# A change to a kernel

A Trainium2 kernel in raw Bass. Each change is traced through the code before it is run; then its result is given, and at the end why.

## The inputs

From the reference program:

~~~python
D_MODEL = 1024
BATCH = 1
SEQ = 256
DEPTH = 2
CHUNK = 64
D_PLE = 256
N_EVEN = (DEPTH + 1) // 2
N_ODD = DEPTH // 2
D_FF = 2816
A_HEADS = 8
A_KV_HEADS = 2
A_GROUP = A_HEADS // A_KV_HEADS
A_HEAD_DIM = 64
A_WIDTH = A_HEADS * A_HEAD_DIM
A_KV_WIDTH = A_KV_HEADS * A_HEAD_DIM
A_WINDOW = 128
A_PREV_CHUNKS = A_WINDOW // CHUNK
B_WIDTH = 512
B_BLOCKS = 8
B_BLOCK = B_WIDTH // B_BLOCKS
B_CONV = 4
RG_C = 8.0
AB_PROJ = A_WIDTH + 2 * A_KV_WIDTH + 2 * B_WIDTH
C_HEADS = 8
C_HEAD_DIM = 128
C_WIDTH = C_HEADS * C_HEAD_DIM
C_CONV = 4
C_PROJ = 4 * C_WIDTH + 2 * C_HEADS
DN_ALPHA = (2.0 * DEPTH) ** 0.25
DN_BETA = (8.0 * DEPTH) ** -0.25
LN_EPS = 1e-5
NORM_EPS = 1e-6
NEG = -1e30
GRID_W = 64
CTX_LEN = 256
HEAD_DIM = 64
A_GROUP_2 = A_HEADS // A_KV_HEADS
B_HEADS = 8
NA_ROWS = 8
NA_COLS = 16
Q_BLOCK = 128
ROPE_THETA = 10000.0
MLA_HEADS = 16
MLA_Q_LORA = 768
MLA_KV_LORA = 256
MLA_NOPE_DIM = 64
MLA_ROPE_DIM = 32
MLA_V_DIM = 64
CONV_WIDTH = 3
N_MOD = 6
EPS = 1e-6
def setup_inputs(seed=0):
    out = dict(first_inputs(seed))
    for name, value in second_inputs(seed + 1).items():
        if name != "x":
            out[name + "_2"] = value
    return out
def setup_inputs(seed=0):
    import zlib
    import numpy as np
    out = dict(_drawn_inputs(seed))
    spreads = {}
    factors = {'ple_bg': 8.0,
     'a_sinks': 8.0,
     'b_conv_b': 5.25,
     'b_ba': 8.0,
     'b_bx': 8.0,
     'c_norm_g': 8.0,
     'ctx_2': 5.83,
     'l0_q_gain_2': 8.0,
     'l0_k_gain_2': 8.0,
     'l0_rpb_2': 27.446,
     'l0_ln1_b_2': 2.795,
     'l0_conv_b_2': 8.0,
     'l0_ln2_b_2': 2.795,
     'l1_cq_gain_2': 8.0,
     'l1_ckv_gain_2': 8.0,
     'l1_w_uq_2': 5.629,
     'l1_ln1_b_2': 2.929,
     'l1_conv_b_2': 36.611,
     'l1_ln2_b_2': 2.867}
    for name, (base, spread) in spreads.items():
        noise = np.random.default_rng([zlib.crc32(name.encode()), seed]).standard_normal(out[name].shape)
        drawn = base * np.exp(spread * noise) if base else spread * noise
        out[name] = jnp.asarray(drawn.astype(out[name].dtype))
    for name, factor in factors.items():
        out[name] = (out[name] * factor).astype(out[name].dtype)
    return out
~~~

## The kernel

This version passes the check below. Parts that the changes do not touch are left out, as marked.

~~~python
from contextlib import ExitStack
import numpy as np
import concourse.bass as bass
from concourse import mybir
F32 = mybir.dt.float32
F32R = mybir.dt.float32r
ACT = mybir.ActivationFunctionType
ALU = mybir.AluOpType
AX = mybir.AxisListType
P = 128
D = 1024
KC = D // P
T = 256
F = 2816
NT = F // P
NPAIR = NT // 2
CH = 64
SLOT = 2048
# ... lines 19 to 52 left out
N_PCOL = _n
# ... lines 54 to 62 left out
RING = 5
# ... lines 64 to 79 left out
LOADS = []
# ... lines 81 to 84 left out
TILES = []
# ... lines 86 to 177 left out
NB = 6
# ... lines 179 to 195 left out
LN_GB = {name: (f"ln_g{k // 3}{k % 3}", f"ln_b{k // 3}{k % 3}") for k, name in enumerate(LN_TO_PARTS[0:6])}
# ... lines 197 to 209 left out
        self.sem, self.names, self.done = sem, list(names), 0
# ... lines 211 to 218 left out
def build_program(nc, wstream, params, consts, xin, cin, pin, wab, crow, out):
    with ExitStack() as top:
        pe, act, dve, pool, sp = nc.tensor, nc.scalar, nc.vector, nc.gpsimd, nc.sync
        sem = lambda name: top.enter_context(nc.semaphore(name))
# ... lines 223 to 239 left out
        X, H = put("X", [2, KC, T], over=("XH", 0)), put("H", [2, KC, T], over=("XH", 16384))
        xc = put("xc", [2, KC, 2, T], F32R, ("XH", 0))
        xc_whole = put("xc_whole", [2, KC, 2, T], over=("XH", 0))
        Z = put("Z", [2, KC, T])
        big = put("big", [17408])
        wh = put("wh", [NB, KC, P], F32R, ("big", 0))
        wl = put("wl", [NB, KC, P], F32R, ("big", 24576))
# ... lines 247 to 252 left out
        PV = put("PV", [N_PCOL])
# ... lines 254 to 268 left out
        ps = top.enter_context(nc.psum_tensor("ps", [P, 8, 512], F32))
        def const(name):
            return CN[:, CCOL[name]:CCOL[name] + dict(CONSTS)[name]]
        def pcol(name, i=0, n=1):
            return PV[:, PCOL[name] + i:PCOL[name] + i + n]
        ident, mean, ones = const("ident"), const("mean"), const("ones")
        xs2, xo = (put(n, [KC, 2, T], F32R, ("XH", at)) for n, at in (("xs2", 16384), ("xo", 0)))
        flat = lambda buf, k: buf[:, 2 * k:2 * k + 2, :].rearrange("p a n -> p (a n)")
# ... lines 277 to 279 left out
        in_params, in_x0, in_consts, in_p, in_ctx, in_wab, out_done = (
            sem(n) for n in ("in_params", "in_x_first", "in_consts", "in_p", "in_ctx", "in_wab", "out_done"))
        in_x = [in_x0] + [sem(f"in_x_pair{q}") for q in (1, 2, 3)]
        slot_loaded = [sem(f"slot_loaded{i}") for i in range(RING)]
        high_part, low_part = sem("high_part_done"), sem("low_part_done")
        proj_done, raw_done = sem("proj_tile_done"), sem("raw_tile_done")
        gate_up_done, down_done = sem("gate_up_done"), sem("down_done")
# ... lines 287 to 293 stand in the diff
        z_scaled, z_done, x_done = sem("z_scaled"), sem("z_done"), sem("x_done")
        mean_done, centred, squared, var_done = (sem(n) for n in ("mean_done", "centred", "squared", "var_done"))
        ln_done, rstd_done, z_normed, eps_set = (sem(n) for n in ("ln_done", "rstd_done", "z_normed", "eps_set"))
        z_paired_pool = sem("z_paired_by_pool")
        z_paired, squares_paired, down_bank = sem("z_paired"), sem("squares_paired"), sem("down_bank_done")
# ... lines 299 to 314 left out
        signal = {"wl": low_part, "pj": proj_done, "gu": gate_up_done, "dn": down_done, "ada": ada_done,
# ... lines 316 to 324 left out
        def slot(n):
            return ring[:, n % RING, :]
        def loaded(n):
            return slot_loaded[n % RING], 16 * (n // RING + 1)
        def tile_of(i):
            n, down, half = TILES[i]
            if down:
                return slot(n).rearrange("p (j c m) -> p j c m", j=2, m=P)[:, half, :, :]
            return slot(n).rearrange("p (c m) -> p c m", c=KC)[:, :, half * P:(half + 1) * P]
# ... lines 334 to 362 stand in the diff
        def dve_xlow(name, src):
            k = 4 * XSPLITS.index(name)
            for q in range(4):
                c = slice(2 * q, 2 * q + 2)
                dve.wait_ge(x_high, k + q + 1)
                dve.tensor_tensor(xs[:, c, 1, :], src[:, c, :], xs[:, c, 0, :].bitcast(F32),
                                  ALU.subtract).then_inc(x_low, 1)
        def x_split(name):
            return x_low, 4 * (XSPLITS.index(name) + 1)
        def pe_tile(i, b, parts=None, x=xs):
            w = BUF[i]
            pe.wait_ge(low_part, i + 1)
            for c in range(KC):
                if parts is not None and c % 2 == 0:
                    pe.wait_ge(x_low, parts + c // 2 + 1)
                pe.matmul(row(b), wh[:, w, c, :], x[:, c, 0, :], start=(c == 0), stop=False)
                pe.matmul(row(b), wl[:, w, c, :], x[:, c, 0, :], start=False, stop=False)
                mm = pe.matmul(row(b), wh[:, w, c, :], x[:, c, 1, :], start=False, stop=(c == KC - 1))
            mm.then_inc(proj_done, 1)
        def pe_wait_high(parts, c, normed=None):
            if normed is not None and c % 2 == 0:
                pe.wait_ge(x_even, 4 * LN_TO_PARTS.index(normed) + c // 2 + 1)
            elif c % 2 == (normed is not None):
                pe.wait_ge(x_high, parts + c // 2 + 1)
        def pe_three_tiles(i, banks, parts, x=xs, normed=None, third=None):
            def with_high(k, c):
                w = BUF[i + k]
                pe.matmul(row(banks[k]), wh[:, w, c, :], x[:, c, 0, :], start=(c == 0), stop=False)
                pe.matmul(row(banks[k]), wl[:, w, c, :], x[:, c, 0, :], start=False, stop=False)
            def with_low(k, c):
                mm = pe.matmul(row(banks[k]), wh[:, BUF[i + k], c, :], x[:, c, 1, :], start=False, stop=(c == KC - 1))
                if c == KC - 1:
                    mm.then_inc(proj_done, 1)
            pe.wait_ge(low_part, i + 2)
# ... lines 397 to 400 left out
            pe.wait_ge(low_part, i + 3)
# ... lines 402 to 405 left out
            for c in range(KC):
                if c % 2 == 0:
                    pe.wait_ge(x_low, parts + c // 2 + 1)
# ... lines 409 to 412 left out
        def x_parts(name):
            return 4 * XSPLITS.index(name)
# ... lines 415 to 417 left out
        def act_cond(j):
            act.dma_start(cond[j][:, :], crow[:, j, :]).then_inc(in_cond[j], 16)
        def act_cond_silu(j, load):
            act.wait_ge(in_cond[j], 16 * load)
            act.activation(cond[j][:, :], cond[j][:, :], ACT.Silu).then_inc(cond_ready[j], 1)
# ... lines 423 to 426 left out
        def dve_ada_both(f, n):
# ... lines 428 to 432 left out
            if n % 2 == 0:
                dve.wait_ge(*loaded(ADA_AT[a]))
# ... lines 435 to 439 left out
        def dve_ada_x(k, u):
            a = 4 * len(ADA_PAIRS) + 2 * k + (u > 0)
            block = 16 + 3 * k + u
            if u == 1:
                dve.wait_ge(*loaded(ADA_AT[a]))
# ... lines 445 to 537 left out
        def dve_centre(name, q):
# ... lines 539 to 541 left out
            dve.tensor_tensor(z, z, spread(row(ln_banks(name)[0])), ALU.subtract).then_inc(centred, 1)
# ... lines 543 to 554 left out
        def dve_less_mean(name, q):
# ... lines 556 to 561 left out
            dve.tensor_tensor(z, z, spread(row(ln_banks(name)[0])), ALU.subtract).then_inc(less_mean, 1)
# ... lines 563 to 570 left out
        def dve_low_of_gained(name, q):
            dve.wait_ge(x_high, x_parts(X_AFTER[name]) + q + 1)
            dve.wait_ge(z_gained, 8 * LNS.index(name) + 2 * q + 2)
            for c in (2 * q, 2 * q + 1):
                low = dve.scalar_tensor_tensor(xs[:, c, 1, :], Z[:, 0, c, :], pcol(LN_GB[name][1], c),
                                               xs[:, c, 0, :].bitcast(F32), ALU.add, ALU.subtract)
            low.then_inc(x_low, 1)
        def dve_modulated_low(name, q):
# ... lines 579 to 584 left out
            dve.wait_ge(x_high, x_parts(X_AFTER[name]) + q + 1)
            dve.wait_ge(low_whole, 8 * k + 2 * q + 2)
            c = slice(2 * q, 2 * q + 2)
            dve.tensor_tensor(x_target(name, 1, c), x_whole(name, c), x_target(name, 0, c).bitcast(F32),
                              ALU.subtract).then_inc(x_low, 1)
        def dve_layer_norm(name, ahead=()):
# ... lines 591 to 609 left out
        def dve_moments(name):
# ... lines 611 to 614 left out
            dve.tensor_tensor(lnv[:, 0:T], row(ln_banks(name)[1]), rstd[:, 0:T], ALU.subtract).then_inc(var_ready, 1)
# ... lines 616 to 651 left out
        def act_x_high(name, c):
# ... lines 653 to 659 left out
            if c % 2:
                h.then_inc(x_high, 1)
# ... lines 662 to 689 left out
        def act_token_norm(name):
# ... lines 691 to 701 left out
            for c in range(KC):
# ... lines 703 to 706 left out
                h.then_inc(x_high if c % 2 else x_even, 1)
        def dve_token_norm(name):
# ... lines 709 to 718 left out
            def high_half(j):
                dve.tensor_scalar(tok_z[:, j, 2 * T:4 * T], ps[:, 2 * j + 1, :], tok_mv[:, j, 0:1], tok_rs[:, j, :],
                                  ALU.subtract, ALU.mult).then_inc(tok_high_half, 1)
# ... lines 722 to 731 left out
            for q in range(4):
                dve.wait_ge(x_high, x_parts(X_AFTER[name]) + q + 1)
# ... lines 734 to 738 left out
                dve.tensor_tensor(xs[:, c, 1, :], X[:, 0, c, :], xs[:, c, 0, :].bitcast(F32), ALU.subtract).then_inc(x_low, 1)
# ... lines 740 to 746 left out
        def act_scale(name, halves=slice(0, 1)):
            if name in X_AFTER.values():
                act.wait_ge(x_high, x_parts(name) + 4)
            act.activation(Z[:, halves, :, :], X[:, halves, :, :], ACT.Copy, scale=ALPHA).then_inc(z_scaled, 1)
        def act_residual_of_gained(name, c0, c1):
            act.wait_ge(*x_split(name))
            act.wait_ge(x_high, x_parts(name) + 4)
# ... lines 754 to 758 left out
        def act_residual(name, c0=0, c1=KC):
            n, j = LN_COLS.index(name[0:4]), ln_half(name)
            if name in X_AFTER:
                act.wait_ge(*x_split(X_AFTER[name]))
                act.wait_ge(x_high, x_parts(X_AFTER[name]) + 4)
            else:
                act.wait_ge(h_made, KC)
            for c in range(c0, c1):
                z = act.activation(Z[:, j, c, :], Z[:, j, c, :], ACT.Identity, scale=ln_res[:, n, 0, c:c + 1],
# ... lines 768 to 781 left out
        def pe_ffn(f, name, normed=None):
            i0, x = TILE0[name], xs2 if name == "ffn1_1" else xs
            def three(out, wi, x_hi, x_lo, c, start):
                w = BUF[wi]
                pe.matmul(out, wh[:, w, c, :], x_hi, start=start, stop=False, skip_group_check=True)
                pe.matmul(out, wl[:, w, c, :], x_hi, start=False, stop=False, skip_group_check=True)
                return pe.matmul(out, wh[:, w, c, :], x_lo, start=False, stop=True, skip_group_check=True)
            def gate_up(t, parts=range(2)):
                for k in parts:
                    pe.wait_ge(low_part, i0 + 3 * t + k + 1)
                    for c in range(KC):
# ... lines 793 to 809 stand in the diff
                    out, w = outs[k][0], BUF[i0 + outs[k][1]]
                    pe.matmul(out, wh[:, w, c, :], x[:, c, 0, :], start=(c == 0 and k != 1), stop=False,
                              skip_group_check=True)
                    pe.matmul(out, wl[:, w, c, :], x[:, c, 0, :], start=False, stop=False, skip_group_check=True)
                def with_low(k, c):
                    return pe.matmul(outs[k][0], wh[:, BUF[i0 + outs[k][1]], c, :], x[:, c, 1, :], start=False, stop=True,
                                     skip_group_check=True)
                pe.wait_ge(low_part, i0 + 2)
                for c in range(KC):
                    pe_wait_high(x_parts(name), c, normed)
                    with_high(0, c)
                    with_high(1, c)
                pe.wait_ge(low_part, i0 + 4)
                for c in range(KC):
                    with_high(2, c)
                for c in range(KC):
                    if c % 2 == 0:
                        pe.wait_ge(x_low, x_parts(name) + c // 2 + 1)
                    with_low(0, c)
                    mm = with_low(1, c)
                mm.then_inc(gate_up_done, 1)
                for c in range(KC):
                    with_low(2, c)
            def residual_of_tokens():
# ... lines 834 to 837 left out
                r = Z if f in (1, 3) else X
# ... lines 839 to 842 left out
            def down_of_tokens(t):
                i = i0 + 3 * t + 2
                pe.wait_ge(low_part, i + 1)
# ... lines 846 to 850 left out
                for j in range(2):
                    h_hi, h_lo = hh[:, t % 2, j * P:(j + 1) * P], hl[:, t % 2, j * P:(j + 1) * P]
                    for h in range(2):
                        out = ps[:, 2 * j + h, :]
                        w_hi, w_lo = (w[:, BUF[i], 4 * h:4 * h + 4, :].rearrange("p c m -> p (c m)") for w in (wh, wl))
# ... lines 856 to 861 left out
            def down_of_features(t):
                pe.wait_ge(low_part, i0 + 3 * t + 3)
                pe.wait_ge(hidden_low, NT * f + t + 1)
                for o in range(KC):
                    mm = three(ps[:, o // 2, (o % 2) * T:(o % 2 + 1) * T], i0 + 3 * t + 2, hh[:, t % 2, :],
                               hl[:, t % 2, :], o, start=(t == 0 and o % 2 == 0))
                    if t == NT - 1 and o in (1, 3, 5):
                        mm.then_inc(down_bank, 1)
                mm.then_inc(down_done, 1)
            down = down_of_tokens if f < 4 else down_of_features
            if f:
# ... lines 873 to 880 stand in the diff
                down(t - 1)
            down(NT - 1)
        def act_ffn(f, name, src, conv=None, ahead=0, after=(), late=()):
            i0 = TILE0[name]
            if f:
                act.wait_ge(gate_up_done, NT * f)
            else:
                for q in range(4):
# ... lines 889 to 901 stand in the diff
                act.wait_ge(gate_up_done, n + 1)
                if conv is None:
                    act.activation(sg[:, k, :], gate, ACT.Silu).then_inc(silu_done, 1)
                else:
                    v = NT * (f - 4) + t
                    act.activation(cg[:, k, :], gate, ACT.Identity, scale=pcol(f"l{conv}_cw", NT + t),
                                   bias=pcol(f"l{conv}_cb", t)).then_inc(conv_mid, 1)
                    act.wait_ge(conv_side, 2 * v + 2)
                    act.activation(sg[:, k, :], cg[:, k, :], ACT.Silu).then_inc(silu_done, 1)
                act.wait_ge(hidden_done, n + 1)
                act.activation(hh[:, t % 2, :], hT[:, k, :], ACT.Copy).then_inc(hidden_high, 1)
# ... lines 913 to 923 stand in the diff
                    act_high(i0 + 3 * t + 3)
                    act_high(i0 + 3 * t + 4)
                else:
                    for i in after:
                        act_high(i)
                hidden(t)
                if t + 1 < NT:
                    act_high(i0 + 3 * t + 5)
                if f == 5 and t in (2, 3):
                    residual(t - 2)
# ... lines 934 to 941 stand in the diff
        def dve_ffn(f, name, src, coef, conv=None, ahead=0, after=(), late=(), beside=None):
            i0 = TILE0[name]
            if f == 0:
                for q in range(4):
# ... lines 946 to 954 stand in the diff
                if conv is not None:
                    v = NT * (f - 4) + t
                    dve.wait_ge(conv_mid, v + 1)
                    dve.scalar_tensor_tensor(cg[:, k, 1:T], gate[:, 0:T - 1], pcol(f"l{conv}_cw", t), cg[:, k, 1:T],
# ... lines 959 to 963 left out
                if f < 4:
                    dve.scalar_tensor_tensor(hT[:, k, :], up, 0.5 / ALPHA, sg[:, k, :], ALU.mult, ALU.mult).then_inc(hidden_done, 1)
                else:
                    dve.tensor_tensor(hT[:, k, :], sg[:, k, :], up, ALU.mult).then_inc(hidden_done, 1)
# ... lines 968 to 975 stand in the diff
                if t + 1 < NT:
                    dve_low(i0 + 3 * t + 3)
                    dve_low(i0 + 3 * t + 4)
                else:
# ... lines 980 to 982 left out
                if t + 1 < NT:
                    dve_low(i0 + 3 * t + 5)
# ... lines 985 to 993 left out
            for c in range(KC):
# ... lines 995 to 997 left out
                y, z = ps[:, c // 2, (c % 2) * T:(c % 2 + 1) * T], Z[:, 0, c, :]
# ... lines 999 to 1001 left out
        def pe_raw_tiles(section, first, n_tiles, kc, rhs, N, bank, per_slot=2, M=P):
            for t in range(n_tiles):
                n = AT[section, first + t // per_slot]
                if t % per_slot == 0:
                    pe.wait_ge(*loaded(n))
# ... lines 1007 to 1113 left out
        def act_attention(*parts, beside=()):
            steps, base = att_steps(parts)
            n = len(steps)
            for i in range(n + 3):
                j = i - 2
                if 0 <= j < n:
                    if j >= 2:
                        act.wait_ge(valued, base + j - 1)
                    for h in range(2):
                        act.wait_ge(transposed, 2 * (base + j) + h + 1)
                        act.activation(steps[j][0]["pt"][j % 2][:, 512 * h:512 * h + 512], ps[:, 4 + h, :],
                                       ACT.Copy).then_inc(p_copied, 1)
# ... lines 1126 to 1160 left out
        def ab_scores(i, banks):
            qt, hp = i // 2, i % 2
            n = FIRST["alibi"] + qt
            if hp == 0:
                pe.wait_ge(*loaded(n))
# ... lines 1166 to 1183 left out
        def pe_mixer_ab():
# ... lines 1185 to 1207 left out
            def out_chunk(n, features):
                i, c = TILE0["ab_out"] + n, (n + 4) % KC
                pe.wait_ge(x_low, 4 * XSPLITS.index("ab2") + n // 2 + 1)
                pe.wait_ge(low_part, i + 1)
# ... lines 1212 to 1233 left out
        def act_mixer_ab():
# ... lines 1235 to 1240 left out
            for t in range(12):
# ... lines 1242 to 1248 left out
                if t >= 8:
                    act.wait_ge(*tile_done(t0 + t))
                    act.activation(ab_q[:, t - 8, :], row(BANK_ORDER[t % 4]), ACT.Copy, scale=0.125).then_inc(ab_out_a, 1)
# ... lines 1252 to 1266 left out
            act.activation(ab_k[:, :], row(BANK_ORDER[0]), ACT.Copy).then_inc(ab_out_a, 1)
# ... lines 1268 to 1270 left out
            for tt in range(2):
                act.wait_ge(*raw_tile("ab_in", 1 + tt))
                act.activation(ab_v[:, tt, :], ps[:, BANK_ORDER[1 + tt], 0:P], ACT.Copy).then_inc(ab_out_a, 1)
            def y_high(q):
                c = slice(2 * q, 2 * q + 2)
                act.activation(xs[:, c, 0, :], ab_y[:, c, :], ACT.Copy).then_inc(x_high, 1)
# ... lines 1277 to 1291 left out
        def dve_mixer_ab():
# ... lines 1293 to 1355 left out
            def y_low(n, q):
                c = slice(2 * q, 2 * q + 2)
                dve.wait_ge(x_high, k + n + 1)
                dve.tensor_tensor(xs[:, c, 1, :], ab_y[:, c, :], xs[:, c, 0, :].bitcast(F32),
                                  ALU.subtract).then_inc(x_low, 1)
# ... lines 1361 to 1381 left out
        def dve_add_branch(section, name, t, coef, half=0):
# ... lines 1383 to 1386 left out
            else:
                dve.wait_ge(*raw_tile(section, 8 * half + t))
# ... lines 1389 to 1397 left out
        def pe_ple_proj(i, part):
            n = AT[f"ple_p_{i}{part}", 0]
            pe.wait_ge(*loaded(n))
# ... lines 1401 to 1425 left out
        def act_ple(i):
            t0 = TILE0[f"ple_g_{i}"]
            def x_high_of_pair(q):
                c = slice(2 * q, 2 * q + 2)
                act.wait_ge(x_ple, 2 * q + 2)
                act.activation(xs2[:, c, 0, :], X[:, 0, c, :], ACT.Copy).then_inc(x_high, 1)
# ... lines 1432 to 1454 left out
        def dve_ple(i):
            t0 = TILE0[f"ple_g_{i}"]
            def x_low_of_pair(q):
                c = slice(2 * q, 2 * q + 2)
                dve.wait_ge(x_high, x_parts("ffn1_1") + q + 1)
                dve.tensor_tensor(xs2[:, c, 1, :], X[:, 0, c, :], xs2[:, c, 0, :].bitcast(F32),
                                  ALU.subtract).then_inc(x_low, 1)
# ... lines 1462 to 1501 left out
        def act_even_high(q):
# ... lines 1503 to 1505 left out
            act.activation(e_xh[:, :, c, :], H[:, :, c, :], ACT.Copy).then_inc(e_x_high, 1)
        def dve_even_low(q):
            c = slice(2 * q, 2 * q + 2)
            dve.wait_ge(e_x_high, q + 1)
            dve.tensor_tensor(e_xl[:, :, c, :], H[:, :, c, :], e_xh[:, :, c, :].bitcast(F32),
                              ALU.subtract).then_inc(e_x_low, 1)
# ... lines 1512 to 1541 left out
        c_gate_v = Steps(sem("c_gate_vector"), ["eps", "b", "a", "neg", "sp", "g", "E", "eDm0", "eDm1", "gl", "b2", "left",
# ... lines 1543 to 1567 left out
        def pe_mixer_c():
# ... lines 1569 to 1590 left out
            def flipped(name, src, waits, bank):
# ... lines 1592 to 1662 left out
            pe.wait_ge(*loaded(FIRST["c_g"]))
# ... lines 1664 to 1787 left out
            pe_three_tiles(TILE0["c_out"], (0, 1, 2), x_parts("c2"), xo, third=lambda: pe.wait_ge(c_z_a, 8))
# ... lines 1789 to 1792 left out
        def act_mixer_c():
            t0 = TILE0["c_k"]
            def tap(t):
                act.wait_ge(*tile_done(t0 + t))
                act.activation(c_tile(t), row(C_BANK[t]), ACT.Copy, scale=pcol("c_cw", 72 + c_channel(t))).then_inc(c_tap, 1)
# ... lines 1798 to 1803 left out
            def copied(name, dst, bank):
                for g in G2:
                    act.wait_ge(*c_inv_p.at((name, g)))
                    act.activation(dst[:, g, :, :], heads_of(4 + 2 * g + bank), ACT.Copy).then_inc(*c_inv_a((name, g)))
# ... lines 1808 to 1828 left out
            act.wait_ge(*c_gate_v.at("sp"))
# ... lines 1830 to 2071 left out
            dve.scalar_tensor_tensor(g_u, g_u, 0.0, g_e, ALU.max, ALU.add).then_inc(*c_gate_v("sp"))
# ... lines 2073 to 2270 left out
        def pe_slot_tile(s, half, b, hi, lo, ready=None, before=0, N=2 * T):
# ... lines 2272 to 2326 left out
        def pe_even_mixer():
            hi, lo = (lambda c: e_xh[:, :, c, :]), (lambda c: e_xl[:, :, c, :])
# ... lines 2329 to 2408 left out
        def act_even_mixer():
# ... lines 2410 to 2427 left out
            act.activation(e_vt[:, :], ps[:, 7, :], ACT.Copy).then_inc(*e_out("vt"))
# ... lines 2429 to 2431 left out
            for t in range(4):
                act.wait_ge(raw_done, R_IN + 7 + t)
                act.activation(e_qB[:, t, :], ps[:, t, :], ACT.Copy, scale=0.125).then_inc(*e_out(f"qB{t}"))
# ... lines 2435 to 2437 left out
            act.activation(e_vA[:, :, :], four(6), ACT.Copy).then_inc(*e_out("vA"))
            for t in range(4):
                act.wait_ge(raw_done, R_IN + 11 + t)
                act.activation(e_kB[:, t, :], ps[:, t, :], ACT.Copy).then_inc(*e_out(f"kB{t}"))
# ... lines 2442 to 2444 left out
            for tt in range(4):
                act.wait_ge(raw_done, R_IN + 15 + tt)
                act.activation(e_vB[:, tt, :], ps[:, tt, :], ACT.Copy).then_inc(*e_out(f"vB{tt}"))
            def y_high(j, q):
# ... lines 2449 to 2454 left out
                act.activation(e_yh[:, j, c, :], e_y[:, j, c, :], ACT.Copy).then_inc(e_y_high, 1)
# ... lines 2456 to 2463 left out
        def dve_even_mixer():
# ... lines 2465 to 2494 left out
            def y_low(j, q):
                c = slice(2 * q, 2 * q + 2)
                dve.wait_ge(e_y_high, 4 * j + q + 1)
                dve.tensor_tensor(e_yl[:, j, c, :], e_y[:, j, c, :], e_yh[:, j, c, :].bitcast(F32),
                                  ALU.subtract).then_inc(e_y_low, 1)
# ... lines 2500 to 2518 left out
        def pe_both_ffn():
            def three(out, i, c, hi, lo, start):
                w = BUF[i]
                pe.matmul(out, fwh[:, w, c, :], hi, start=start, stop=False, skip_group_check=True)
                pe.matmul(out, fwl[:, w, c, :], hi, start=False, stop=False, skip_group_check=True)
                return pe.matmul(out, fwh[:, w, c, :], lo, start=False, stop=True, skip_group_check=True)
            def gate_up_tile(t, k):
                return F0 + 5 * (t // 2) + 2 * (t % 2) + k
            def gate_or_up(t, k, j=None):
                b, i = 4 + 2 * (t % 2) + k, gate_up_tile(t, k)
                out, x = (ps[:, b, :], slice(0, 2)) if j is None else (ps[:, b, j * T:(j + 1) * T], j)
                pe.wait_ge(low_part, i + 1)
# ... lines 2531 to 2533 left out
            def down(t):
                i = F0 + 5 * (t // 2) + 4 if t < NT - 2 else B0
                pe.wait_ge(low_part, i + 1)
# ... lines 2537 to 2543 left out
            def last_down(j, k):
                i = last_tile(NPAIR * j + k)
                hi, lo = last_parts(NPAIR * j + k)
                pe.wait_ge(low_part, i + 1)
# ... lines 2548 to 2563 left out
            for c in range(KC):
                if c % 2 == 0:
                    pe.wait_ge(x_low, x_parts("l0_c") + c // 2 + 1)
# ... lines 2567 to 2569 left out
            mm.then_inc(gate_up_done, 1)
            gate_or_up(1, 0, 1)
            gate_or_up(1, 1, 1).then_inc(gate_up_done, 1)
            down(0)
            for t in range(2, NT):
                gate_or_up(t, 0)
                gate_or_up(t, 1).then_inc(gate_up_done, 1)
# ... lines 2577 to 2587 left out
        def act_both_ffn():
# ... lines 2589 to 2607 left out
            def hidden(t, ahead=()):
                k, n = t % 2, G0 + t
                act.wait_ge(gate_up_done, n + 1)
# ... lines 2611 to 2618 left out
                buf, at = hidden_of(t)
                act.wait_ge(hidden_done, n + 1)
                act.activation(fh[:, k, :, :], buf[:, at, :, :], ACT.Copy).then_inc(hidden_high, 1)
            def last_high(m):
# ... lines 2623 to 2628 left out
                buf, at = hidden_of(2 * k)
                act.activation(next(last_parts(m)), buf[:, at:at + 2, j, :], ACT.Copy).then_inc(f_high, 1)
# ... lines 2631 to 2674 left out
        def dve_both_ffn():
# ... lines 2676 to 2706 left out
            def hidden(t, ahead=()):
# ... lines 2708 to 2719 left out
                buf, at = hidden_of(t)
                dve.wait_ge(silu_done, n + 1)
                dve.tensor_tensor(buf[:, at, :, :], fsg[:, k, :, :], up, ALU.mult).then_inc(hidden_done, 1)
                dve.wait_ge(hidden_high, n + 1)
                dve.tensor_tensor(fl[:, k, :, :], buf[:, at, :, :], fh[:, k, :, :].bitcast(F32),
                                  ALU.subtract).then_inc(hidden_low, 1)
            def last_low(m):
                j, k = divmod(m, NPAIR)
                buf, at = hidden_of(2 * k)
                hi, lo = last_parts(m)
                dve.wait_ge(f_high, m + 1)
                dve.tensor_tensor(lo, buf[:, at:at + 2, j, :], hi.bitcast(F32), ALU.subtract).then_inc(f_low, 1)
# ... lines 2732 to 2844 left out
        def act_m_high(s):
            act.wait_ge(*loaded(m_load(s)))
# ... lines 2847 to 2859 left out
            act.activation(m_wh[M_PLACE[s]][:, 0:n], slot(m_load(s))[:, 0:n], ACT.Copy).then_inc(m_w_high, 1)
        def dve_m_low(s, halves=(0, 1)):
# ... lines 2862 to 2864 left out
            low = dve.tensor_tensor(ring_low[:, m_load(s) % RING, at], slot(m_load(s))[:, at],
                                    m_wh[M_PLACE[s]][:, at].bitcast(F32), ALU.subtract)
            if halves[-1]:
                low.then_inc(m_w_low, 1)
        def act_y_high(q):
# ... lines 2870 to 2872 left out
            act.activation(m_yh[:, c, :], m_y[:, c, :], ACT.Copy).then_inc(m_y_high, 1)
        def dve_y_low(q):
            dve.wait_ge(m_y_high, q + 1)
            c = slice(2 * q, 2 * q + 2)
            dve.tensor_tensor(m_yl[:, c, :], m_y[:, c, :], m_yh[:, c, :].bitcast(F32), ALU.subtract).then_inc(m_y_low, 1)
        def pe_odd_mixer():
            pe.wait_ge(h_made, KC)
            half, both = lambda c: H[:, 0, c, :], lambda c: H[:, :, c, :]
# ... lines 2881 to 2962 left out
        def act_odd_mixer():
# ... lines 2964 to 2969 left out
            for t in range(6):
                act.wait_ge(raw_done, R_IN + t + 1)
                act.activation(m_cq_sq[:, t, :], row(t % 4), ACT.Square)
                act.activation(m_cq[:, t, :], row(t % 4), ACT.Copy).then_inc(*m_a(f"cq{t}"))
# ... lines 2974 to 2982 left out
            for q in range(3):
                act.activation(m_cqh[:, 2 * q:2 * q + 2, :], m_cq[:, 2 * q:2 * q + 2, :], ACT.Copy).then_inc(*m_a(f"cqh{q}"))
            for t in range(2):
                act.wait_ge(raw_done, R_IN + 7 + t)
                act.activation(m_ckv_sq[:, t, :], ps[:, 2 + t, :], ACT.Square)
                act.activation(m_ckv[:, t, :], ps[:, 2 + t, :], ACT.Copy).then_inc(*m_a(f"ckv{t}"))
            act.wait_ge(raw_done, R_IN + 9)
            act.activation(m_kr[0:ROPE, :], ps[0:ROPE, 0, :], ACT.Copy).then_inc(*m_a("kr"))
# ... lines 2991 to 2993 left out
            for c in range(2):
                act.activation(m_ckvh[:, c, :], m_ckv[:, c, :], ACT.Copy).then_inc(*m_a(f"ckvh{c}"))
# ... lines 2996 to 3002 left out
            for t in range(4):
                act.wait_ge(*raw_tile("l1_uq", 8 + t))
                act.activation(m_qr[:, t, :], row(t % 4), ACT.Copy, scale=m_scale).then_inc(*m_a(f"qr{t}"))
            for t in range(8):
                act.wait_ge(*raw_tile("l1_ukv", t))
                act.activation(m_k[0:NOPE, 2 * t, :], ps[0:64, t % 4, :], ACT.Copy).then_inc(*m_a(f"kn{t}"))
            for s_ in range(2):
                for tt in range(4):
                    act.wait_ge(*raw_tile("l1_ukv", 8 + 4 * s_ + tt))
                    act.activation(m_v[:, tt, s_ * 512:(s_ + 1) * 512], ps[:, tt, :],
                                   ACT.Copy).then_inc(*m_a(f"v{s_}{tt}"))
# ... lines 3014 to 3019 left out
        def dve_odd_mixer():
            dve_layer_norm("l0_2c")
            for c in range(KC):
                g, b = ln_cols("l0_2c", c)
                dve.wait_ge(z_normed, 4 * LN_LATE.index("l0_2c") + c // 2 + 1)
                dve.tensor_scalar(H[:, 1, c, :], Z[:, 1, c, :], g, b, ALU.mult, ALU.add).then_inc(h_made, 1)
            for i, (name, dst, N, n, gain) in enumerate((("cq", m_cq, T, 6, "cq_gain"),
# ... lines 3027 to 3035 left out
                if name == "cq":
                    dve_m_low(0)
                    for q in range(3):
                        dve.wait_ge(*m_a.at(f"cqh{q}"))
                        c = slice(2 * q, 2 * q + 2)
                        low = dve.tensor_tensor(m_cql[:, c, :], m_cq[:, c, :], m_cqh[:, c, :].bitcast(F32), ALU.subtract)
                    low.then_inc(*m_v_("cql"))
                    dve_m_low(1)
                else:
                    dve_m_low(2)
                    for c in range(2):
                        dve.wait_ge(*m_a.at(f"ckvh{c}"))
                        low = dve.tensor_tensor(m_ckvl[:, c, :], m_ckv[:, c, :], m_ckvh[:, c, :].bitcast(F32), ALU.subtract)
                    low.then_inc(*m_v_("ckvl"))
# ... lines 3050 to 3115 left out
        def act_program():
# ... lines 3117 to 3123 left out
            act_ffn(1, "ffn2_0", None, ahead=4, after=tiles("ple_g_0"), late=third("ple_g_0"))
            act_token_norm("ffn2_0")
            act_ple(0)
            act_ffn(2, "ffn1_1", X[:, 0], ahead=4, after=tiles("c_k"), late=third("c_k"))
# ... lines 3128 to 3133 left out
            act_ffn(3, "ffn2_1", None, ahead=4, after=tiles("ple_g_1"), late=third("ple_g_1"))
# ... lines 3135 to 3143 left out
            act_ffn(5, "l1", None, conv=1, ahead=4)
            act.preload_act_table_set("natural_log_exp_and_others")
            act_moments("l1_2")
            act_factor("l1_2")
            for c in range(0, KC, 2):
                act.wait_ge(z_normed, 4 * LN_LATE.index("l1_2") + c // 2 + 1)
# ... lines 3150 to 3155 stand in the diff
            half = lambda c: 0.5
            dve_ffn(0, "ffn1_0", X[:, 0], half, after=tiles("ab_in"), late=third("ab_in"))
            dve.wait_ge(in_consts, 16)
            dve_token_norm("ffn1_0")
            dve_mixer_ab()
            dve_norm_to_parts("ab")
            dve_ffn(1, "ffn2_0", None, half, ahead=4, after=tiles("ple_g_0"), late=third("ple_g_0"))
            dve_token_norm("ffn2_0")
            dve_ple(0)
            dve_ffn(2, "ffn1_1", X[:, 0], half, ahead=4, after=tiles("c_k"), late=third("c_k"))
# ... lines 3166 to 3168 left out
            dve_ffn(3, "ffn2_1", None, half, ahead=4, after=tiles("ple_g_1"), late=third("ple_g_1"))
# ... lines 3170 to 3175 left out
            dve_ffn(5, "l1", None, lambda c: MOD[:, 1, 40 + c, 0:1], conv=1, ahead=4)
            dve_moments("l1_2")
            dve_less_mean("l1_2", 3)
            for q in range(4):
# ... lines 3180 to 3182 left out
                dve.tensor_scalar(X[:, 0, c, :], Z[:, 0, c, :], pcol("l1_ln2g", c), pcol("l1_ln2b", c), ALU.mult,
                                  ALU.add).then_inc(out_odd, 1)
        def pool_program():
            for name in MOMENTS[:-2]:
                pool_pairs(name)
            pool.wait_ge(*m_v_.at("k_rope"))
            for h in range(0, MLA_H, 4):
                pool.tensor_copy(m_k[NOPE:NOPE + ROPE, h:h + 4, :],
                                 m_kr[0:ROPE, :].unsqueeze(1).broadcast_to([ROPE, 4, 2 * T])).then_inc(k_spread, 1)
# ... lines 3192 to 3205 stand in the diff
                    sp.wait_ge(signal[name], value)
                src = wstream[bass.ds(r, 1), :, :].rearrange("a p n -> p (a n)")
                sp.dma_start(slot(n), src).then_inc(slot_loaded[n % RING], 16)
            for q in range(4):
                sp.wait_ge(out_even, q + 1)
                sp.wait_ge(out_odd, q + 1)
                sp.dma_start(out[:, 2 * q:2 * q + 2, :], X[:, 0, 2 * q:2 * q + 2, :]).then_inc(out_done, 16)
            sp.wait_ge(out_done, 64)
# ... lines 3214 to 3292 left out
def _layout(x):
# ... lines 3294 to 3367 left out
    return dict(
        wstream=w, params=pv, consts=_consts(), xin=_features(x["x"][0].T), cin=_features(x["ctx_2"][0].T),
# ... lines 3370 to 3381 left out
~~~

## The check

Each version is built for the chip and then run in the instruction-level simulator with its race detector on. The run must end, and the outputs must be finite and agree with the reference within bounds. A version can fail by a data race, a semaphore race, a deadlock, NaN or inf, wrong values, a read of memory that it has not written, or a refusal by the build. The simulator fills memory that was never written with NaN and refuses most reads of bytes that still belong to an earlier tile. The race detector takes semaphore waits and drains, with what follows from them, as order. Queue order serves between TensorE's matmuls and transposes, except in the row-tile case below; on another engine it does not order a compute instruction's write after an earlier compute instruction's read, whatever the distance. It also counts as data races, when nothing orders them, two engines on one PSUM bank and 32-partition quadrant, reads included; two matmuls from different row tiles of one tiling mode into one bank and quadrant; and two Pool instructions in which different Q7 cores both read or both write the same 16 partitions, the cores being counted from each operand's start partition. A wait on an engine's compute instruction covers its earlier compute instructions. Most reads of SBUF or PSUM bytes last written under another tensor's name are refused, padding included.

## Change 1, to the kernel above

~~~diff
--- before.py
+++ after.py
@@ -287,7 +287,9 @@
         ada_done, in_cond = sem("ada_slot_done"), [sem("in_cond_x"), sem("in_cond_ctx")]
         x_high, x_low = sem("x_high_done"), sem("x_low_done")
         x_even = sem("x_high_even_block")
-        in_slot0, first_high, first_low = sem("in_slot0_first_half"), sem("first_half_high"), sem("first_half_low")
+        zeros_set = sem("zeros_set")
+        in_piece = [sem(f"in_slot0_piece{q}") for q in range(3)]
+        first_high, first_low = sem("first_pieces_high"), sem("first_pieces_low")
         silu_done, hidden_done = sem("silu_done"), sem("hidden_done")
         hidden_high, hidden_low = sem("hidden_high_done"), sem("hidden_low_done")
         conv_mid, conv_side = sem("conv_mid_done"), sem("conv_side_done")
@@ -334,29 +336,30 @@
         def parts_of(i):
             hi, lo = (fwh, fwl) if TILE0["l0"] <= i < TILE0["l1"] else (wh, wl)
             return hi[:, BUF[i], :, :], lo[:, BUF[i], :, :]
-        def act_high(i):
+        def act_high(i, tiles_done=1):
             act.wait_ge(*loaded(TILES[i][0]))
             if PREV[i] is not None:
                 name, value = TAKEN[PREV[i]]
                 act.wait_ge(signal[name], value)
-            act.activation(parts_of(i)[0], tile_of(i), ACT.Copy).then_inc(high_part, 1)
-        def dve_low(i):
+            act.activation(parts_of(i)[0], tile_of(i), ACT.Copy).then_inc(high_part, tiles_done)
+        def dve_low(i, tiles_done=1):
             hi, lo = parts_of(i)
             dve.wait_ge(high_part, i + 1)
-            dve.tensor_tensor(lo, tile_of(i), hi.bitcast(F32), ALU.subtract).then_inc(low_part, 1)
-        def act_high_half(i, h):
-            c = slice(4 * h, 4 * h + 4)
-            if h == 0:
-                act.wait_ge(in_slot0, 16)
-            else:
-                act.wait_ge(*loaded(TILES[i][0]))
-            act.activation(parts_of(i)[0][:, c, :], tile_of(i)[:, c, :], ACT.Copy).then_inc(high_part if h else first_high, 1)
-        def dve_low_half(i, h):
-            hi, lo = parts_of(i)
-            c = slice(4 * h, 4 * h + 4)
-            dve.wait_ge(*((high_part, i + 1) if h else (first_high, i + 1)))
-            dve.tensor_tensor(lo[:, c, :], tile_of(i)[:, c, :], hi[:, c, :].bitcast(F32),
-                              ALU.subtract).then_inc(low_part if h else first_low, 1)
+            dve.tensor_tensor(lo, tile_of(i), hi.bitcast(F32), ALU.subtract).then_inc(low_part, tiles_done)
+        def piece_columns(q):
+            return slice(SLOT // 4 * q, SLOT // 4 * (q + 1))
+        def piece_of_slot(n, q):
+            return slot(n)[:, piece_columns(q)].rearrange("p (c u m) -> p u c m", c=2, u=2)
+        def piece_of_parts(buf, n, q):
+            return buf[:, 3 * n:3 * n + 2, 2 * q:2 * q + 2, :]
+        def act_high_piece(n, q):
+            act.wait_ge(*((in_piece[q], 16) if n == 0 and q < 3 else (in_x[q], 32) if q < 3 else loaded(n)))
+            act.activation(piece_of_parts(wh, n, q), piece_of_slot(n, q), ACT.Copy).then_inc(first_high, 1)
+        def dve_low_piece(n, q):
+            dve.wait_ge(first_high, 4 * n + q + 1)
+            low = dve.tensor_tensor(piece_of_parts(wl, n, q), piece_of_slot(n, q), piece_of_parts(wh, n, q).bitcast(F32),
+                                    ALU.subtract)
+            low.then_inc(first_low, 1)
         def act_xhigh(src):
             for c in range(0, KC, 2):
                 act.activation(xs[:, c:c + 2, 0, :], src[:, c:c + 2, :], ACT.Copy).then_inc(x_high, 1)
@@ -793,17 +796,20 @@
                         mm = three(ps[:, 4 + t % 4, k * T:(k + 1) * T], i0 + 3 * t + k, x[:, c, 0, :], x[:, c, 1, :],
                                    c, start=(c == 0))
                 mm.then_inc(gate_up_done, 1)
+            def warm_up():
+                pe.wait_ge(zeros_set, 1)
+                for n in range(4):
+                    pe.matmul(ps[:, 7, :], Z[:, 0, 0, 0:P], Z[:, 0, 0:2, :], start=True, stop=True)
             def gate_up_of_input():
-                pe.wait_ge(first_low, 2)
-                for c in range(KC):
-                    if c == 4:
-                        pe.wait_ge(low_part, 2)
-                    if c % 2 == 0:
-                        pe.wait_ge(x_low, x_parts(name) + c // 2 + 1)
-                    for k in range(2):
-                        mm = three(ps[:, 4, k * T:(k + 1) * T], i0 + k, x[:, c, 0, :], x[:, c, 1, :], c,
-                                   start=(c == 0 and k == 0))
-                mm.then_inc(gate_up_done, 1)
+                for t in range(2):
+                    for c in range(KC):
+                        if c % 2 == 0:
+                            pe.wait_ge(first_low, 4 * t + c // 2 + 1)
+                            pe.wait_ge(x_low, x_parts(name) + c // 2 + 1)
+                        for k in range(2):
+                            mm = three(ps[:, 4 + t, k * T:(k + 1) * T], 3 * t + k, x[:, c, 0, :], x[:, c, 1, :], c,
+                                       start=(c == 0 and k == 0))
+                    mm.then_inc(gate_up_done, 1)
             def gate_up_first():
                 outs = [(ps[:, 4, 0:T], 0), (ps[:, 4, T:2 * T], 1), (ps[:, 5, 0:T], 3)]
                 def with_high(k, c):
@@ -873,8 +879,8 @@
                 gate_up_first()
                 gate_up(1, (1,))
             else:
+                warm_up()
                 gate_up_of_input()
-                gate_up(1)
             down(0)
             for t in range(2, NT):
                 gate_up(t)
@@ -889,13 +895,11 @@
                     c = slice(2 * q, 2 * q + 2)
                     act.wait_ge(in_x[q], 16)
                     act.activation(xs[:, c, 0, :], src[:, c, :], ACT.Copy).then_inc(x_high, 1)
-                    if q % 2:
-                        act_high_half(0, q // 2)
-                        act_high_half(1, q // 2)
-                act.dma_start(PV[:, :], params).then_inc(in_params, 16)
+                    act_high_piece(0, q)
                 act.dma_start(ident, consts[:, 0:P]).then_inc(in_ident, 16)
-                act_cond(0)
-            if f in (0, 1, 3):
+                for q in range(4):
+                    act_high_piece(1, q)
+            if f in (1, 3):
                 act_cond(1)
             def hidden(t):
                 n, k, gate = NT * f + t, t % 4, ps[:, 4 + t % 4, 0:T]
@@ -913,11 +917,18 @@
             def residual(part):
                 c0, c1 = 4 * part, 4 * part + 4
                 act_residual("l1_1", c0, c1)
-            for i in range(ahead if f else 2, 5):
-                act_high(i0 + i)
+            if f == 0:
+                act_high(2, 3)
+            else:
+                for i in range(ahead, 5):
+                    act_high(i0 + i)
             if f in (1, 3):
                 act_residual_of_gained(name, 0, KC)
             hidden(0)
+            if f == 0:
+                act.dma_start(PV[:, :], params).then_inc(in_params, 16)
+                act_cond(0)
+                act_cond(1)
             act_high(i0 + 5)
             for t in range(1, NT):
                 if t + 1 < NT:
@@ -934,8 +945,10 @@
                 if f == 0 and t == 1:
                     act.dma_start(CN[:, P:], consts[:, P:]).then_inc(in_consts, 16)
                     act.dma_start(PT_[:, :, :, :], pin).then_inc(in_p, 16)
+                if f == 0 and t == 2:
                     act_cond_silu(0, 1)
-                if t == 1 and f in (0, 1, 3):
+                    act_cond_silu(1, 1)
+                if t == 1 and f in (1, 3):
                     act_cond_silu(1, (1, 2, 2, 3)[f])
             for i in late:
                 act_high(i)
@@ -946,9 +959,9 @@
                     c = slice(2 * q, 2 * q + 2)
                     dve.wait_ge(x_high, q + 1)
                     dve.tensor_tensor(xs[:, c, 1, :], src[:, c, :], xs[:, c, 0, :].bitcast(F32), ALU.subtract).then_inc(x_low, 1)
-                    if q % 2:
-                        dve_low_half(0, q // 2)
-                        dve_low_half(1, q // 2)
+                    dve_low_piece(0, q)
+                for q in range(4):
+                    dve_low_piece(1, q)
             def hidden(t):
                 n, k = NT * f + t, t % 4
                 gate, up = ps[:, 4 + k, 0:T], ps[:, 4 + k, T:2 * T]
@@ -968,8 +981,11 @@
                 dve.wait_ge(hidden_high, n + 1)
                 dve.tensor_tensor(hl[:, t % 2, :], hT[:, k, :], hh[:, t % 2, :].bitcast(F32),
                                   ALU.subtract).then_inc(hidden_low, 1)
-            for i in range(ahead if f else 2, 5):
-                dve_low(i0 + i)
+            if f == 0:
+                dve_low(2, 3)
+            else:
+                for i in range(ahead, 5):
+                    dve_low(i0 + i)
             hidden(0)
             dve_low(i0 + 5)
             for t in range(1, NT):
@@ -3150,6 +3166,7 @@
                 act.activation(X[:, 0, c, :], Z[:, 0, c, :], ACT.Identity, scale=pcol("l1_ln2g", c),
                                bias=pcol("l1_ln2b", c)).then_inc(out_even, 1)
         def dve_program():
+            dve.memset(Z[:, 0, 0:2, :], 0.0).then_inc(zeros_set, 1)
             dve.memset(ln_eps[:, 0:1], 1e-5)
             dve.memset(ln_eps[:, 2:3], 1e-5 / ALPHA ** 2)
             dve.memset(ln_eps[:, 1:2], 1e-6).then_inc(eps_set, 1)
@@ -3192,14 +3209,17 @@
             for name in MOMENTS[-2:]:
                 pool_pairs(name)
         def sp_program():
+            def load_piece(n, q):
+                src = wstream[bass.ds(LOADS[n], 1), :, piece_columns(q)].rearrange("a p n -> p (a n)")
+                sp.dma_start(slot(n)[:, piece_columns(q)], src).then_inc(slot_loaded[n] if q == 3 else (in_piece, in_x)[n][q], 16)
             for q in range(4):
                 sp.dma_start(X[:, 0, 2 * q:2 * q + 2, :], xin[:, 2 * q:2 * q + 2, :]).then_inc(in_x[q], 16)
-                if q % 2:
-                    half = slice(SLOT // 2 * (q // 2), SLOT // 2 * (q // 2 + 1))
-                    src = wstream[bass.ds(LOADS[0], 1), :, half].rearrange("a p n -> p (a n)")
-                    sp.dma_start(slot(0)[:, half], src).then_inc(slot_loaded[0] if q == 3 else in_slot0, 16)
+                load_piece(0, q)
+            for q in range(4):
+                sp.wait_ge(x_high, q + 1)
+                load_piece(1, q)
             for n, r in enumerate(LOADS):
-                if n == 0:
+                if n < 2:
                     continue
                 if n >= RING:
                     name, value = FREED[n - RING]
~~~

### Trace

1. Hunks in order.
 - Semaphores: `in_slot0` goes; `zeros_set`, `in_piece[0..2]` and reworded `first_high`/`first_low` come.
 - Helpers: `act_high` and `dve_low` take `tiles_done`. The half-slot helpers become quarter-slot pieces, which touch `wh`/`wl` buffers `3n`, `3n+1`, the ring slots, `first_high` and `first_low`.
 - PE: `warm_up` writes bank 7 from Z; `gate_up_of_input` covers t=0 and t=1, banks 4 and 5. `gate_up(1)` goes for f=0.
 - ACT: pieces for slots 0 and 1; PV and cond loads move after `hidden(0)`; `act_high(2, 3)` replaces tiles 2 to 4; cond silu moves to t=2.
 - DVE: pieces for both slots; `dve_low(2, 3)` replaces tiles 2 to 4; a memset of Z at the start.
 - SP: quarter loads of slots 0 and 1; the main loop starts at n=2.

2. Piece geometry. `piece_columns(q)` is 512 columns, viewed as c=2, u=2, m=128, giving [u, c, m]. The old tile view puts column `256*c + 128*half + m` at chunk c, so piece q holds chunks 2q and 2q+1 of both tiles. `buf[:, 3n:3n+2, 2q:2q+2, :]` is [2, 2, 128]. Shapes and chunks agree. n=0 fills buffers 0, 1 and n=1 fills buffers 3, 4. Whether slot 1 holds tiles 3 and 4, and whether BUF maps them so, is in left-out lines.

3. Does reuse of `in_x[q]` let a wait be met by the wrong load? ACT waits `act.wait_ge(in_x[q], 16)`, then increments `x_high`. SP does `sp.wait_ge(x_high, q + 1)` before `load_piece(1, q)`, which adds 16 more. The second 16 therefore follows the first wait, and `(in_x[q], 32)` needs both complete. For q=3 the first load uses `in_x[3]` and the second `slot_loaded[1]`, each to 16. ACT's x_high work never waits for slot 1, so no cycle arises. This closes on `sp.wait_ge(x_high, q + 1)`.

4. Warm-up. Z chunks 0 and 1 are memset by DVE in F32 under the name Z, and `pe.wait_ge(zeros_set, 1)` orders the read. The operands are [128,128] stationary and 512 moving columns, so the output is one 2 KiB bank, legal by the Trainium skill's PSUM page. Bank 7 is next used by PE at t=3, with a start flag. MATMULs complete in program order on TensorE, so nothing there collides. It closes.

5. First PE trips. For t=0, c=0, PE waits `first_low >= 1` and `x_low >= 1`; at c=6 it waits for 4. For t=1 it waits for 5 to 8. DVE adds one to `first_low` per piece, eight in all, after `first_high >= 4n + q + 1`. Every piece wait has a source. The only start flag per bank is k=0, c=0; k=1 writes other columns whose bits are clear. `gate_up_done` becomes 1, then 2.

6. Does the tile counter `high_part` still equal the tile index? Before the change, the second halves added one each for tiles 0 and 1 (2), then tiles 2, 3, 4 brought it to 5, and `act_high(i0 + 5)` brought it to 6. That matches `dve.wait_ge(high_part, i + 1)` with i=5. After the change, `act_high_piece` ends in `.then_inc(first_high, 1)` for every q and n; it never touches `high_part`. `act_high(2, 3)` gives 3. Five tiles are converted but only three counted: the two increments of tiles 0 and 1 went with the half helpers. `low_part` is in the same state: pieces increment only `first_low`, and `dve_low(2, 3)` gives 3.

7. What does the shortfall of two do? `dve_low(2, 3)` waits `high_part >= 3`: met. PE's `down(0)` waits `low_part >= 3`: met. `hidden(0)` completes on ACT and DVE, since `gate_up_done >= 1` holds. ACT issues `act_high(5)`: `high_part` = 4. DVE reaches `dve_low(5)` and waits for 6.

8. ACT at t=1 runs `act_high(6)` (5) and `act_high(7)` (6), assuming their loads and buffer releases arrive. That frees `dve_low(5)`, and `low_part` becomes 4. DVE enters its loop at t=1; directly after the `for` stands `if t + 1 < NT:` with `dve_low(i0 + 3 * t + 3)`, so `dve_low(6)` waits `high_part >= 7`, with the count at 6.

9. Can ACT produce the seventh? Its next `high_part` increment is `act_high(i0 + 3 * t + 5)`, tile 8, after `hidden(t)` at t=1. That `hidden(1)` passes `gate_up_done >= 2`, issues Silu, then blocks on `act.wait_ge(hidden_done, n + 1)` with n=1, so 2 is needed. `hidden_done` is 1. The second increment is in DVE's `hidden(1)`, which cannot come before `dve_low(6)` on DVE's stream. DVE waits for ACT's tile 8, and ACT waits for DVE's hidden tile 1. Neither moves.

10. Could PE or another line break the cycle? PE after `down(0)` enters `gate_up(2)` and waits `low_part >= 7`, with 4 reached; it increments neither count. The old count was exact without further sources, and the printed f=0 path from the pieces to `hidden(1)` holds no other increment of `high_part`. Should a release wait in step 8 stall sooner, ACT stops sooner and DVE stays at `dve_low(5)`: still a hang.

11. Does the lag first let data be touched too early? The waits compare against larger values than the counts supply, so each is met late or never. `dve_low(2)` starts after tile 2's own increment. `dve_low(5)` starts after tile 7's. A reload of slot 0 gated on `low_part` comes after the pieces, since DVE does them before tile 2. FREED's values are left out.

12. Remaining places. PV and cond loads keep their own semaphores. `act_cond(1)` still runs once in f=0, so `act_cond_silu(1, 1)` waits 16 and f=1 keeps load 2. A compute increment of 3 is unusual: the Trainium skill's overview gives compute increments as 1, which leaves a small chance of a build refusal, though no printed line shows such a check.

13. Weighing: the missing two counts in `high_part` form a cycle between ACT and DVE at t=1 on every schedule. Nothing found earlier is a race or a bad read. The forecast is a deadlock in the first feed-forward block.

Verdict before the run: it deadlocks (chance of passing: 4 in 100).

### Result

The version deadlocked.

~~~text
DeadlockException: Deadlock detected!
simulate(): machine quiescent with 65 timeline(s) still parked — deadlock:
  core 0 I-15668: parked on SemWait { wait: SyncWait { sync_type: semaphore, id: 135, ant_name: Some("hidden_done"), wait_mode: sem_ge_imm, wait_value: Some(2), wait_reg: None }, receive_overhead_ns: 8 }
  core 0 I-19262: parked on SemWait { wait: SyncWait { sync_type: semaphore, id: 116, ant_name: Some("high_part_done"), wait_mode: sem_ge_imm, wait_value: Some(7), wait_reg: None }, receive_overhead_ns: 7 }
  core 0 I-23042: parked on SemWait { wait: SyncWait { sync_type: semaphore, id: 141, ant_name: Some("z_done"), wait_mode: sem_ge_imm, wait_value: Some(2), wait_reg: None }, receive_overhead_ns: 35 }
[cut]
~~~

## Trying a fix

Step 6 found this fault, and steps 7 to 9 its cycle: the messages park `hidden_done` at 2 and `high_part_done` at 7. A repair must supply the two missing counts in both `high_part` and `low_part`; tile 2's conversion follows every piece, so it can carry all five. The message is cut.

~~~diff
--- before.py
+++ after.py
@@ -919,5 +919,5 @@
                 act_residual("l1_1", c0, c1)
             if f == 0:
-                act_high(2, 3)
+                act_high(2, 5)
             else:
                 for i in range(ahead, 5):
@@ -983,5 +983,5 @@
                                   ALU.subtract).then_inc(hidden_low, 1)
             if f == 0:
-                dve_low(2, 3)
+                dve_low(2, 5)
             else:
                 for i in range(ahead, 5):
~~~

After tile 2 both counts stand at 5, so tile 5 brings them to 6 and every later wait of `i + 1` is exact again. The pieces precede tile 2 on ACT and on DVE, so the count covers finished work. The failing run got through the build with an increment of 3, so 5 is likely accepted. The remaining risk is hidden: the placement of tiles 3 and 4 in slot 1, or a race later in the kernel, beyond the old stop. Chance of passing: 85 in 100.

The patched version passed the check.

By the code both counts agree with the tile index from tile 5 on, and the run bears out that the waits are now met; it was a simulator run, not one on a chip. The patch cures the fault and keeps the quarter-slot pieces and the warm-up. The counts of tiles 0, 1, 3 and 4 arrive only with tile 2; the values in `FREED`, by which slots are reloaded, are left out. Neither hunk was run alone, so the need for each is not proven by a run.

## Why change 1 failed

The rule comes from the code: `high_part` and `low_part` must each be able to reach `i + 1` without work that itself waits for that count, and must not reach it before tile `i` is converted, since waits such as `dve.wait_ge(high_part, i + 1)` compare with that. Counts may arrive together, as those of tiles 0 to 4 do in the patch. Before the change the second-half helpers, with `high_part if h else first_high` and its twin for `low_part`, gave one count for each of tiles 0 and 1. A chip would hang too, as the Trainium skill's page on debugging hangs describes for unsatisfiable waits (not run).

The trace in hindsight. Steps 6 to 9 decided it. One statement in step 11 is false: of the waits it says "each is met late or never", but `dve_low(2, 3)` waits for `high_part` 3 and gets it on time from tile 2, as step 7 had it. Step 12's doubt about a refused increment is settled for this check: the failing version built and ran with 3, and the patched version passed with 5. The mapping of slot 1 to tiles 3 and 4 and the values of `FREED` rested on left-out lines; the patched version, which keeps both, supports them in the simulator only.

To carry over. When a change moves some tiles onto new semaphores while later waits still compare the old one with the tile index, recount the old semaphore at the waits past the moved tiles, on the producing and the consuming engine. Do not stop at the first: here the wait for tile 5 was still met, by later tiles, and the wait for tile 6 was not.
